# A change to a kernel

A Trainium2 kernel in raw Bass. Each change is traced through the code before it is run; then its result is given, and at the end why.

## The inputs

From the reference program:

~~~python
D_MODEL = 1024
BATCH = 1
SEQ = 256
DEPTH = 2
CTX_LEN = 256
GRID_W = 64
N_BRANCH = 4
BRANCH_W = D_MODEL // N_BRANCH
HEAD_DIM = 64
GDN_HEADS = BRANCH_W // HEAD_DIM
GDN_CHUNK = 64
CONV_K = 5
RET_HEADS = BRANCH_W // HEAD_DIM
RET_CHUNK = 128
GQA_HEADS = BRANCH_W // HEAD_DIM
GQA_KV_HEADS = 2
Q_BLOCK = 128
FNET_GROUPS = 4
FNET_GROUP_DIM = BRANCH_W // FNET_GROUPS
ROPE_THETA = 10000.0
ROPE_FREQS = HEAD_DIM // 4
D_FF = 2816
N_EXPERTS = 8
TOP_K = 2
N_DENSE = (DEPTH + 1) // 2
N_MOE = DEPTH // 2
EPS = 1e-6
A_QKV = 3 * BRANCH_W
A_Z = BRANCH_W
A_AB = 4 * GDN_HEADS
B_W = 4 * BRANCH_W
C_Q = GQA_HEADS * HEAD_DIM
C_KV = 2 * GQA_KV_HEADS * HEAD_DIM
D_W = FNET_GROUPS * FNET_GROUP_DIM
OFF_B = A_QKV + A_Z + A_AB
OFF_C = OFF_B + B_W
OFF_D = OFF_C + C_Q + C_KV
P_IN = OFF_D + D_W
kernel_name = "hybrid_dit_prefix_block"
_drawn_inputs = setup_inputs
def setup_inputs(seed: int = 0) -> dict:
    key = jax.random.key(seed)
    ks = jax.random.split(key, 28)
    f32 = jnp.float32
    D = D_MODEL
    def nrm(k, shape, scale):
        return jax.random.normal(k, shape, f32) * scale
    dt = jnp.exp(jax.random.uniform(ks[10], (DEPTH, 2, GDN_HEADS), f32, math.log(1e-3), math.log(1e-1)))
    ret_base = np.log(-np.log1p(-(2.0 ** (-5.0 - np.arange(RET_HEADS)))))
    return {
        "x": nrm(ks[0], (BATCH, SEQ, D), 1.0),
        "c": nrm(ks[1], (BATCH, D), 1.0),
        "ctx": nrm(ks[2], (BATCH, CTX_LEN, D), 1.0),
        "c_ctx": nrm(ks[3], (D,), 1.0),
        "ada_w": nrm(ks[4], (DEPTH, D, 6 * D), 0.5 * D ** -0.5),
        "ada_b": nrm(ks[5], (DEPTH, 6 * D), 0.02),
        "norm_g": 1.0 + nrm(ks[6], (DEPTH, 4, D), 0.05),
        "w_in": nrm(ks[7], (DEPTH, D, P_IN), D ** -0.5),
        "conv_w": nrm(ks[8], (DEPTH, CONV_K, A_QKV), CONV_K ** -0.5),
        "gdn_a_log": jnp.log(jax.random.uniform(ks[9], (DEPTH, 2, GDN_HEADS), f32, 1.0, 16.0)),
        "gdn_dt_bias": dt + jnp.log(-jnp.expm1(-dt)),
        "gdn_norm_g": 1.0 + nrm(ks[11], (DEPTH, HEAD_DIM), 0.05),
        "ret_log_decay_raw": jnp.asarray(ret_base, dtype=f32) + nrm(ks[12], (DEPTH, 2, RET_HEADS), 0.1),
        "ret_norm_g": 1.0 + nrm(ks[13], (DEPTH, BRANCH_W), 0.05),
        "qk_norm_g": 1.0 + nrm(ks[14], (DEPTH, 2, HEAD_DIM), 0.05),
        "w_branch": nrm(ks[15], (DEPTH, N_BRANCH, BRANCH_W, D), BRANCH_W ** -0.5),
        "w_gate": nrm(ks[16], (DEPTH, N_BRANCH, D, D), D ** -0.5),
        "b_gate": nrm(ks[17], (DEPTH, N_BRANCH, D), 0.02),
        "w_out": nrm(ks[18], (DEPTH, D, D), D ** -0.5),
        "ffn_w1": nrm(ks[19], (N_DENSE, D, D_FF), D ** -0.5),
        "ffn_w3": nrm(ks[20], (N_DENSE, D, D_FF), D ** -0.5),
        "ffn_w2": nrm(ks[21], (N_DENSE, D_FF, D), D_FF ** -0.5),
        "moe_router": nrm(ks[22], (N_MOE, D, N_EXPERTS), D ** -0.5),
        "moe_w1": nrm(ks[23], (N_MOE, N_EXPERTS, D, D_FF), D ** -0.5),
        "moe_w3": nrm(ks[24], (N_MOE, N_EXPERTS, D, D_FF), D ** -0.5),
        "moe_w2": nrm(ks[25], (N_MOE, N_EXPERTS, D_FF, D), D_FF ** -0.5),
    }
def setup_inputs(seed=0):
    import zlib
    import numpy as np
    out = dict(_drawn_inputs(seed))
    spreads = {}
    factors = {'gdn_norm_g': 2.739, 'ret_norm_g': 3.147, 'qk_norm_g': 6.115, 'b_gate': 5.327}
    for name, (base, spread) in spreads.items():
        noise = np.random.default_rng([zlib.crc32(name.encode()), seed]).standard_normal(out[name].shape)
        drawn = base * np.exp(spread * noise) if base else spread * noise
        out[name] = __import__('jax').numpy.asarray(drawn.astype(out[name].dtype))
    for name, factor in factors.items():
        out[name] = (out[name] * factor).astype(out[name].dtype)
    return out
~~~

## The kernel

This version passes the check below. Parts that the changes do not touch are left out, as marked.

~~~python
from collections import namedtuple
from contextlib import ExitStack
import concourse.bass as bass
from concourse import mybir
F32 = mybir.dt.float32
F32R = mybir.dt.float32r
F16 = mybir.dt.float16
I32 = mybir.dt.int32
ACT = mybir.ActivationFunctionType
ALU = mybir.AluOpType
AX = mybir.AxisListType.X
P = 128
D = 1024
KD = D // P
SEQ = 256
TOK = 2 * SEQ
NT = TOK // P
DEPTH = 2
BW = 256
HD = 64
NH = BW // HD
OFF_Z, OFF_AB, OFF_RET, OFF_GQA, OFF_F = 768, 1024, 1040, 2064, 2576
D_FF = 2816
NF = D_FF // P
NE = 8
EPS = 1e-6
CW = 256
MW = 32
# ... lines 29 to 35 left out
CH = 64
HALO = 2
TAPS = 5
C_ID, C_ONE, C_U, C_BU, C_BL, C_BO, C_ROPE, C_FD, C_FT = 0, 128, 256, 384, 512, 640, 768, 896, 1152
# ... lines 40 to 52 left out
A_YT = A_FT + 2 * TOK
A_TR = A_YT + 4 * 2 * TOK
A_END = A_TR + 7168
A_GS = KD * TOK
A_WB = A_GS + 6 * D
# ... lines 58 to 69 stand in the diff
    "gq_sq": 1, "gq_rs": 1, "gq_n": 1, "gq_tp": 4, "gq_T": 4, "gq_s": 16, "gq_max": 16, "gq_e": 16, "gq_pt": 16, "gq_ptc": 16, "gq_o": 16, "gq_on": 16, "gq_yt": 2, "gq_y": 2,
    "rt_oc": 1, "rt_n": 1, "rt_tp": 4, "rt_T": 4, "rt_w": 1, "rt_wm": 8, "rt_wok": 4, "rt_s": 8, "rt_p": 8, "rt_o": 8, "rt_var": 1, "rt_rs": 1, "rt_on": 1, "rt_silu": 1, "rt_yt": 2, "rt_y": 2,
    "cT_mm": 8, "cT_ok": 8, "l2_sq": 1, "l2_rs": 1, "l2_ok": 1, "qk_mm": 4, "qk_ok": 4, "gl_mm": 1, "gl_ok": 1, "gl_e": 1,
    "gd_ng": 2, "gd_D": 4, "gd_E": 4, "gd_Eb": 4, "gd_Em": 1, "gd_kk": 2, "gd_M": 4, "gd_Xp": 2, "gd_Xv": 2, "gd_xt": 4, "gd_XT": 4,
    "gd_A": 4, "gd_R": 1, "gd_q": 2, "gd_k": 1, "qt_mm": 4, "qt_ok": 4,
    "lv_mm1": 20, "lv_T1": 20, "lv_mm2": 20, "lv_X": 20, "u_mm": 4, "u_ok": 4, "w_mm": 2, "w_ok": 2,
    "st_w": 14, "st_v": 14, "st_s": 14, "st_S": 14, "st_o": 16, "st_oc": 8, "st_oa": 8,
# ... lines 77 to 85 stand in the diff
        self.semaphore, self.base, self.raised = semaphore, base, 0
    def __call__(self, n):
# ... lines 88 to 93 left out
def build_program(nc, d, out):
    with ExitStack() as ctx:
# ... lines 96 to 99 left out
        bank = [ctx.enter_context(nc.psum_tensor(f"bank{i}", [P, 512], F32)) for i in range(8)]
# ... lines 101 to 103 left out
        uT = sb("uT", [P, KD, TOK])
        ring = sb("ring", [P, RING, KD * CW])
        arena = sb("arena", [P, A_END])
        colB = sb("colB", [P, 62])
        shift = sb("shift", [P, DEPTH, 2, KD, 2])
        scl = sb("scl", [P, DEPTH, 2, KD, 2])
        gpost = sb("gpost", [P, DEPTH, 2, KD, 2])
        stat = sb("stat", [P, 2, 4 * NT])
        bc = sb("bc", [P, 256 + HD + 2 * HD + 8 + 8 + 8])
# ... lines 113 to 116 left out
        S = sb("S", [P, 2, 2, P])
# ... lines 118 to 120 left out
        rt8 = misc[:, 0:KD * NE].rearrange("p (k e) -> p k e", k=KD)
        iota, pick = misc[:, KD * NE:KD * NE + P], misc[:, KD * NE + P:]
        ident = consts[:, C_ID:C_ID + P]
        ones = consts[:, C_ONE:C_ONE + P]
# ... lines 125 to 130 left out
        def area(at, *shape):
            n = 1
            for x in shape:
                n *= x
            v = arena[:, at:at + n]
            names = "abcd"[:len(shape)]
            if len(shape) == 1:
                return v
            return v.rearrange(f"p ({' '.join(names)}) -> p {' '.join(names)}",
                               **{names[i]: shape[i] for i in range(1, len(shape))})
# ... lines 141 to 154 left out
        GB = area(A_YT, 2, D)
        macc = area(A_YT + 2048, 2, D)
# ... lines 157 to 159 left out
        qtil = area(A_TR + 4096, 2, NT, BW)
        kdec = [area(at, NT, BW) for at in (A_CO + 2048, A_TR + 6144)]
# ... lines 162 to 167 stand in the diff
                    for q in range(2)]
        GB_END = A_YT + 2 * D
        dsp = parts("dsp", arena_at + 4 * GB_END, 3 * D, 3, D)
        x_hi = [nc.alloc_sbuf_tensor_at(f"x_hi{q}", [P, n, TOK], F32R, offset=arena_at + 4 * at)
                for q, (n, at) in enumerate(((6, A_HI), (2, GB_END + 6 * D)))]
        x_lo = nc.alloc_sbuf_tensor_at("x_lo", [P, KD, TOK], F32R, offset=u_at)
        hsp = parts("hsp", arena_at + 4 * A_HI, 3 * TOK, 3, TOK)
# ... lines 175 to 182 left out
        def x_high(k):
            return x_hi[k // 6][:, k % 6, :]
# ... lines 185 to 199 left out
        hid = area(0, NF, TOK)
# ... lines 201 to 215 left out
        misc_in, col_in, c_silu, prm_in = sem("misc_in"), sem("col_in"), sem("c_silu"), [sem("prm0"), sem("prm1")]
# ... lines 217 to 219 left out
        slot_free = sem("slot_free")
# ... lines 221 to 224 left out
            def link(ins):
                n[0] += 1
                ins.then_inc(s, 1)
                eng.wait_ge(s, n[0])
# ... lines 229 to 239 left out
        for l in range(DEPTH):
# ... lines 241 to 255 left out
            if l == 0:
                FFN0 = len(slots)
# ... lines 258 to 293 left out
        class Weights:
            def __init__(self, pe):
                self.pe, self.n = pe, 0
            def take(self):
# ... lines 298 to 303 stand in the diff
            def restore(l):
                sp.wait_ge(*sig[l].m_st(MW))
# ... lines 306 to 310 left out
            for n, (src, shape) in enumerate(slots):
# ... lines 312 to 315 left out
                if n >= RING:
                    sp.wait_ge(slot_free, n - RING + 1)
# ... lines 318 to 320 left out
                if n == WIN_SLOT[1][0] + RING - 1:
                    sp.wait_ge(*sig[0].po_h2(NT))
                    sp.dma_start(h_keep, h[:, 2:4, :]).then_inc(kept, 16)
                if n == 1:
                    sp.dma_start(ident, d["consts"][:, C_ID:C_ID + P]).then_inc(ident_in, 16)
                    sp.dma_start(misc[:, :], d["misc"]).then_inc(misc_in, 16)
                if n == FIRST - 1:
                    sp.dma_start(colB[:, :], d["cols"][0]).then_inc(prm_in[0], 16)
                    sp.dma_start(bc[:, :], d["params"][0].partition_broadcast(P)).then_inc(prm_in[0], 16)
                    sp.dma_start(consts[:, C_ONE:], d["consts"][:, C_ONE:]).then_inc(consts_in, 16)
                    sp.dma_start(halfc[:, :], d["halfc"]).then_inc(consts_in, 16)
            for j in range(LOADS):
                n = MOE0 + j
                sp.wait_ge(slot_free, n - RING + 1)
# ... lines 335 to 337 left out
            for t in range(2):
                sp.wait_ge(*sig[1].po_h2(t + 1))
# ... lines 340 to 342 left out
        def _(pe):
            W = Weights(pe)
            def transpose(dst, src):
                return pe.transpose(dst, src, ident)
            def prenorm_T(g_xs, g_tp, g_ok, tiles):
                pe.wait_ge(*g_xs(len(tiles)))
                for k in range(KD):
                    if k >= 4:
                        pe.wait_ge(*g_ok[k % 2](k // 2 - 1))
# ... lines 352 to 362 stand in the diff
                        at = PER * e
                        for c in range(NF // 2):
# ... lines 365 to 380 left out
                            pe.sem_inc(slot_free, 2)
# ... lines 382 to 506 left out
            for l in range(DEPTH):
# ... lines 508 to 886 left out
                for q in range(MW):
                    g, half = q // 2, q % 2
                    br, b = (3, 2, 1, 0)[g // 4], 4 * (g % 2)
                    pe.wait_ge(*g_wlo(q + 1))
                    if g >= 2 and half == 0:
                        pe.wait_ge(*s.mg_add(2 * g - 2))
# ... lines 893 to 899 left out
                    if half:
                        if g % 4 == 0:
                            pe.wait_ge(branch_in[br], 16 * (l + 1))
                        for m in range(2):
                            c = 2 * (g % 4) + m
                            for k in range(2):
                                mm = pe.matmul(bank[b + 2 + m][:, lo:TOK], wbr[:, (3 - br) % 2, k, P * c:P * (c + 1)],
# ... lines 907 to 936 stand in the diff
                            for m in range(2):
                                n = CW * (k % 4) + P * m
                                for i, (w, x) in enumerate(((0, x_high(k)), (0, x_lo[:, k, :]), (1, x_high(k)))):
                                    mm = pe.matmul(bank[4 * (c % 2) + 2 * j + m][:, :], dsp[w][:, q % 3, n:n + P], x,
                                                   start=(k == 0 and i == 0), stop=(k == KD - 1 and i == 2))
                        mm.then_inc(g_used.up, 1)
                    pe.wait_ge(*s.f_hid(NF))
# ... lines 944 to 950 stand in the diff
                                    mm = pe.matmul(bank[2 * t + hf][:, :], hsp[x][:, f % 3, P * t:P * (t + 1)],
                                                   dsp[w][:, q % 3, 512 * hf:512 * (hf + 1)],
                                                   start=(f == 0 and x == w == 0), stop=(f == NF - 1 and x == 1))
                        mm.then_inc(g_used.up, 1)
                    W.n += 3 * NF // 2
                    pe.wait_ge(*g_used(MW + 3 * NF))
# ... lines 957 to 967 stand in the diff
                    pe.matmul(bank[1][:, 0:NE], tri, msk[:, 0, :], start=True, stop=True)
                    for m, (a, b) in enumerate(((ones, tri), (ones, ones))):
                        c = slice(NE * (m + 1), NE * (m + 2))
                        pe.matmul(bank[1][:, c], a, msk[:, 0, :], start=True, stop=False)
                        mm = pe.matmul(bank[1][:, c], b, msk[:, 1, :], start=False, stop=True)
                    mm.then_inc(s.rlog.up, 1)
# ... lines 974 to 980 left out
        def _(act):
# ... lines 982 to 988 left out
            def ada_copy(u):
                act.wait_ge(slot_free, ADA_SLOT[u] + 1)
                if u >= 2:
                    act.wait_ge(ada_sum, u - 1)
                act.copy(ada_rows[:, u % 2, :], bank[4 + u % 2][:, 0:CW]).then_inc(ada_row, 1)
# ... lines 994 to 1000 left out
            def sparse_experts_act(s):
# ... lines 1002 to 1033 left out
                for e in range(NE):
# ... lines 1035 to 1052 left out
                    act.copy(ysp[0][:, 512:D], bank[5][:, :]).then_inc(a.m_y.up, 1)
                act.wait_ge(*a.f_acc(NE + 1))
            def squares(g, g_h, tiles, at):
                for i, t in enumerate(tiles):
                    act.wait_ge(*g_h(i + 1))
                    square(g, t, i, at)
            def square(g, t, before, at):
# ... lines 1060 to 1067 stand in the diff
                for st in ((0, 1) if len(tiles) == NT else (1,)):
                    ins = act.activation(uT[:, k, SEQ * st:SEQ * (st + 1)], bank[k % 4][:, SEQ * st:SEQ * (st + 1)],
# ... lines 1070 to 1082 stand in the diff
                        if i or hf:
                            act.wait_ge(*g(2 * i + hf))
                        act.activation(area(A_TR + 6144, 512), bank[2 * t + hf][:, :], ACT.Square,
                                       accum_out=stat[:, 1, 2 * t + hf:2 * t + hf + 1]).then_inc(g.up, 1)
            for l in range(DEPTH):
                s = sig[l]
                ctx_out = l < DEPTH - 1
                tiles = list(range(NT)) if ctx_out else [2, 3]
                lo = 0 if ctx_out else SEQ
                g_whi, g_wlo, g_xhi, g_xlo, g_used = s.m_y, s.m_hTs, s.m_sel, s.m_sT, s.m_st
# ... lines 1093 to 1104 left out
                def input_high(k):
                    act.wait_ge(*(s.u_odd if k % 2 else s.u_even)(k // 2 + 1))
# ... lines 1107 to 1123 left out
                for i, c0 in enumerate(c0 for part in WIN[:-1] for c0 in part):
# ... lines 1125 to 1129 left out
                    else:
                        for q in range(2):
# ... lines 1132 to 1140 left out
                            half = b[:, :].rearrange("p (a n) -> p a n", a=2)
# ... lines 1142 to 1145 left out
                            else:
                                per = len(toks) // 2
                                t = toks[per * q]
                                rows, c = (zn, 0) if c0 == OFF_Z else (gqn, c0 - OFF_GQA)
# ... lines 1150 to 1190 left out
                for n, (t, hh) in enumerate(work):
# ... lines 1192 to 1195 left out
                    act.activation(Pb[:, n % 2, 0:keys], bank[n % 2][:, 0:keys], ACT.Exp, bias=small[:, n:n + 1],
                                   scale=HD ** -0.5, accum_out=small[:, 16 + n:17 + n]).then_inc(s.gq_e.up, 1)
# ... lines 1198 to 1275 left out
                for c in range(2):
                    act.wait_ge(*s.gdy_tp(c + 1))
                    act.copy(yT[:, 0, c, lo:TOK], bank[c][:, lo:TOK]).then_inc(s.gdy_ok.up, 1)
# ... lines 1279 to 1282 left out
                def gate(n):
                    br, c = (3, 2, 1, 0)[n // KD], n % KD
                    act.wait_ge(*s.mg_mm(n + 1))
                    if n >= 2:
                        act.wait_ge(*s.mg_add(n - 1))
                    act.activation(area(A_TR, 2, TOK)[:, n % 2, lo:TOK], bank[4 * (n // 2 % 2) + n % 2][:, lo:TOK], ACT.Sigmoid,
                                   bias=colB[:, V_BG + 8 * br + c:V_BG + 8 * br + c + 1]).then_inc(s.mg_sig.up, 1)
# ... lines 1290 to 1294 left out
                for q in range(MW):
# ... lines 1296 to 1299 left out
                    act.copy(gsp[0][:, q % 3, :], half_slot(GATES[l], q)).then_inc(g_whi.up, 1)
                    if q % 2 == 0 and q >= 4:
                        gate(q - 4)
# ... lines 1303 to 1334 stand in the diff
                                act.wait_ge(*g_used(MW + 2 * NF))
                            act.wait_ge(*s.f_hid(f + 1))
                            act.copy(hsp[0][:, f % 3, :], hid[:, f, :]).then_inc(g_xhi.up, 1)
                        if q % 4 == 2 and 6 <= q < 2 * NF + 4:
                            c = (q - 6) // 4
                            act.wait_ge(*g_used(MW + 4 * c + 4))
# ... lines 1341 to 1347 left out
                else:
# ... lines 1349 to 1356 left out
                    for t in range(2):
                        if t:
                            act.wait_ge(*s.po_sq2(t))
                        act.activation(area(A_TR + 6144, D), macc[:, t, :], ACT.Square,
                                       accum_out=stat[:, 1, 10 + t:11 + t]).then_inc(s.po_sq2.up, 1)
                    root(stat[:, 1, 10:12], s.po_ss2, s.po_rs2)
        @block.gpsimd
        def _(pool):
            link = linker(pool, pool_chain)
            for l in range(DEPTH):
                s = sig[l]
                ctx_out = l < DEPTH - 1
# ... lines 1369 to 1422 left out
        def _(v):
# ... lines 1424 to 1426 left out
            def mean_eps(x, n, g_ready):
                v.tensor_scalar(x, x, 1.0 / n, EPS, ALU.mult, ALU.add).then_inc(g_ready.up, 1)
            def inverse(x, g_done):
                v.wait_ge(*g_done(1))
                link(v.reciprocal(x, x))
            def normalise(g_sq, g_ss, g_rs, g_xs, tiles, at):
                v.wait_ge(*g_sq(len(tiles)))
                x = stat[:, 0, at + tiles[0]:at + NT]
                mean_eps(x, D, g_ss)
                inverse(x, g_rs)
                for t in tiles:
                    v.tensor_scalar(xs[:, t, :], h[:, t, :], stat[:, 0, at + t:at + t + 1], None, ALU.mult).then_inc(g_xs.up, 1)
            def evacuate(l, sub, g_tp, g_ok, tiles, k):
                v.wait_ge(*g_tp(k + 1))
                for st in ((0, 1) if len(tiles) == NT else (1,)):
                    ins = v.tensor_scalar(uT[:, k, SEQ * st:SEQ * (st + 1)], bank[k % 4][:, SEQ * st:SEQ * (st + 1)],
# ... lines 1443 to 1451 stand in the diff
                    return x.unsqueeze(2).to_broadcast([P, KD, 2])
                bias = per_stream(ada_col[:, l, KD * part:KD * (part + 1)])
                gain = per_stream(ada_col[:, l, 48 + KD * (2 * sub + (what == 2)):48 + KD * (2 * sub + (what == 2) + 1)])
                rows = rows.rearrange("p (k a) -> p k a", a=2)
                dst = (shift, scl, gpost)[what][:, l, sub]
                if what == 0:
                    return v.tensor_tensor(dst, rows, bias, ALU.add)
                raw = mod_raw[:, l, part - 1]
                link(v.tensor_tensor(raw, rows, bias, ALU.add))
# ... lines 1461 to 1475 stand in the diff
                v.wait_ge(*g_sq(2 * nt))
                ss = stat[:, 1, 0:8].rearrange("p (t a) -> p t a", a=2)
                x = stat[:, 1, 8 + t0:12]
                link(v.tensor_tensor(x, ss[:, t0:NT, 0], ss[:, t0:NT, 1], ALU.add))
                mean_eps(x, D, g_ss)
                inverse(x, g_rs)
                v.wait_ge(*g_gb(nt))
                for t in tiles:
                    for hf in range(2):
                        c = slice(512 * hf, 512 * (hf + 1))
                        link(v.scalar_tensor_tensor(area(A_TR + 512 * hf, 512), bank[2 * t + hf][:, :],
                                                    stat[:, 1, 8 + t:9 + t], GB[:, t // 2, c], ALU.mult, ALU.mult))
                        ins = v.tensor_tensor(h[:, t, c], h[:, t, c], area(A_TR + 512 * hf, 512), ALU.add)
                    ins.then_inc(g_h.up, 1)
# ... lines 1490 to 1597 left out
            for l in range(DEPTH):
# ... lines 1599 to 1917 left out
                v.sem_inc(s.gdy_n.up, 1)
                def merge(n):
# ... lines 1920 to 1927 left out
                    ins.then_inc(s.mg_add.up, 1)
                for q in range(MW):
                    v.wait_ge(*g_whi(q + 1))
                    v.tensor_tensor(gsp[1][:, q % 3, :], half_slot(GATES[l], q), gsp[0][:, q % 3, :],
                                    ALU.subtract).then_inc(g_wlo.up, 1)
                    if q % 2:
                        v.wait_ge(*g_wlo(q + 1))
                        v.sem_inc(slot_free, 1)
# ... lines 1936 to 1972 stand in the diff
                                v.wait_ge(*s.f_sil(f + 1))
                                v.tensor_tensor(hid[:, f, :], sil0[:, f % 2, :], bank[4 * (c % 2) + 2 + f % 2][:, :],
                                                ALU.mult).then_inc(s.f_hid.up, 1)
                    post_add(s.po_sq2, s.po_ss2, s.po_rs2, s.gb_ok2, s.po_h2, tiles)
                    continue
                v.wait_ge(*s.rlog(1))
                lg, pick1, pick2, msk, t_a, t_b = (route[:, i] for i in range(6))
# ... lines 1980 to 1983 left out
                def first_max(scores, m, pick):
                    link(v.tensor_reduce(m, scores, AX, ALU.max))
                    link(v.tensor_tensor(t_a, scores, along(m), ALU.is_equal))
                    link(v.scalar_tensor_tensor(t_b, idx, float(-NE), t_a, ALU.add, ALU.mult))
# ... lines 1988 to 1994 stand in the diff
                link(v.scalar_tensor_tensor(lg, pick1, -3.0e38, lg, ALU.mult, ALU.add))
                first_max(lg, m2, pick2)
                link(v.tensor_tensor(e2, m2, m1, ALU.subtract))
                v.sem_inc(s.rcomb.up, 1)
# ... lines 1999 to 2002 left out
                link(v.tensor_tensor(msk, pick1, pick2, ALU.add))
                v.sem_inc(s.rcomb.up, 1)
                link(v.tensor_tensor(pick1, pick1, along(rr), ALU.mult))
# ... lines 2006 to 2012 stand in the diff
                link(v.memset(rank[:, :, NE:NE + 1], -1.0))
                link(v.tensor_reduce(m1[:, 0:1], bank[1][:, 2 * NE:3 * NE], AX, ALU.max))
                link(v.tensor_scalar(crowded[:, :], m1[:, 0:1], float(P), None, ALU.is_gt))
                v.sem_inc(s.f_hid.semaphore, 2)
                v.sem_inc(s.f_acc.semaphore, 1)
                v.sem_inc(s.rcomb.up, 1)
                dense = v.value_load(crowded[0:1, 0:1], min_val=0, max_val=1)
                with v.If(dense):
                    dense_experts_dve(s, sil)
                    v.sem_inc(dve_chain, 1)
                with v.Else():
                    sparse_experts_dve(again)
                v.wait_ge(*s.po_sq2(2))
                mean_eps(stat[:, 1, 10:12], D, s.po_ss2)
                inverse(stat[:, 1, 10:12], s.po_rs2)
                v.wait_ge(*s.gb_ok2(2))
                for t in range(2):
                    link(v.scalar_tensor_tensor(area(A_TR + D * t, D), macc[:, t, :], stat[:, 1, 10 + t:11 + t], GB[:, 1, :],
                                                ALU.mult, ALU.mult))
                    v.tensor_tensor(h[:, 2 + t, :], h[:, 2 + t, :], area(A_TR + D * t, D), ALU.add).then_inc(s.po_h2.up, 1)
# ... lines 2033 to 2077 left out
def vector_tiles(inputs, iota, pick):
# ... lines 2079 to 2085 left out
    cols = [np.concatenate([columns(inputs[name][l]) for name in ("b_gate", "conv_w")], axis=1) for l in range(DEPTH)]
    params = [np.concatenate([np.asarray(inputs[name][l]).reshape(-1) for name in
# ... lines 2088 to 2107 left out
    up = np.stack([columns(a["ffn_w1"][0]), columns(a["ffn_w3"][0])], axis=1).reshape(NF, P, KD * CW)
# ... lines 2109 to 2131 left out
~~~

## The check

Each version is built for the chip and then run in the instruction-level simulator with its race detector on. The run must end, and the outputs must be finite and agree with the reference within bounds. A version can fail by a data race, a semaphore race, a deadlock, NaN or inf, wrong values, a read of memory that it has not written, or a refusal by the build. The simulator fills memory that was never written with NaN and refuses most reads of bytes that still belong to an earlier tile. The race detector takes semaphore waits and drains, with what follows from them, as order. Queue order serves between TensorE's matmuls and transposes, except in the row-tile case below; on another engine it does not order a compute instruction's write after an earlier compute instruction's read, whatever the distance. It also counts as data races, when nothing orders them, two engines on one PSUM bank and 32-partition quadrant, reads included; two matmuls from different row tiles of one tiling mode into one bank and quadrant; and two Pool instructions in which different Q7 cores both read or both write the same 16 partitions, the cores being counted from each operand's start partition. A wait on an engine's compute instruction covers its earlier compute instructions. Most reads of SBUF or PSUM bytes last written under another tensor's name are refused, padding included.

## Change 1, to the kernel above

~~~diff
--- before.py
+++ after.py
@@ -58,12 +58,12 @@
 A_HI = NF * TOK
 V_BG, V_CONV = 0, 32
 REUSED = ("gq_s", "gq_max", "gq_e", "gq_pt", "gq_ptc", "gq_o", "gq_on")
-FOLLOWS = {"ssq2": "ssq1", "rms2": "rms1", "rs2": "rs1", "xs2": "xs1", "tp2": "tp1", "v_even": "u_even", "v_odd": "u_odd",
+FOLLOWS = {"ssq2": "ssq1", "rms2": "gd_XT", "rs2": "qk_mm", "po_ss1": "qk_ok", "po_rs1": "rt_wok", "xs2": "xs1", "tp2": "tp1", "v_even": "u_even", "v_odd": "u_odd",
            "rt_tp": "gq_tp", "rt_T": "gq_T", "rt_yt": "gq_yt", "rt_y": "gq_y", "rt_rs": "gq_rs",
            "u_mm": "gd_D", "u_ok": "gd_E", "qt_mm": "gd_M", "qt_ok": "gd_Eb", "gd_A": "gd_xt", "w_ok": "gd_ng", "w_mm": "gd_Xv"}
 SIGNALS = {
     "ssq1": 4, "rms1": 1, "rs1": 1, "xs1": 4, "tp1": 8, "u_even": 4, "u_odd": 4,
-    "ssq2": 4, "rms2": 1, "rs2": 1, "xs2": 4, "tp2": 8, "v_even": 4, "v_odd": 4,
+    "ssq2": 4, "rms2": 4, "rs2": 4, "xs2": 4, "tp2": 8, "v_even": 4, "v_odd": 4,
     "x_hi": 8, "x_lo": 8, "w_hi": 22, "w_lo": 22, "w_used": 14, "ab_mm": 1, "ab_cp": 1,
     "pad_ok": 1, "win_mm": 23, "win_ok": 23, "conv_ok": 1, "silu_ok": 6, "ab_x": 1, "prm_e": 1, "ab_e": 1, "ab_ok": 1,
     "fn_mm1": 4, "fn_c": 4, "fn_mm2": 2, "fn_ok": 2,
@@ -77,9 +77,9 @@
     "z_silu": 1, "gdy_sq": 1, "gdy_rs": 1, "gdy_n": 1, "gdy_tp": 2, "gdy_ok": 2,
     "mg_mm": 32, "mg_sig": 32, "mg_add": 32,
     "gb_d1": 4, "gb_m1": 4, "gb_ok1": 4, "gb_d2": 4, "gb_m2": 4, "gb_ok2": 4,
-    "po_mm": 1, "po_sq1": 8, "po_ss1": 1, "po_rs1": 1, "po_h1": 4, "po_sq2": 8, "po_ss2": 1, "po_rs2": 1, "po_h2": 4,
+    "po_mm": 4, "po_sq1": 8, "po_ss1": 4, "po_rs1": 4, "po_h1": 4, "po_sq2": 8, "po_ss2": 1, "po_rs2": 1, "po_h2": 4,
     "f_mm": 0, "f_sil": 22, "f_hid": 22, "f_out": 1, "f_acc": 0, "rlog": 0, "rcomb": 0,
-    "m_hTs": 98, "m_y": 98, "m_sel": 30, "m_st": 98, "m_sT": 30, "y_low": 0,
+    "m_hTs": 98, "m_y": 98, "m_sel": 38, "m_st": 98, "m_sT": 38, "y_low": 0,
 }
 class Signal:
     def __init__(self, semaphore, base):
@@ -162,6 +162,8 @@
         decay_to = gs[:, 11, :, :].rearrange("p t n -> p (t n)").rearrange("p (c t x) -> p c t x", c=2, t=NT)
         xs, junk = area(A_TR, NT, D), area(A_TR + 4096, D)
         accT = area(A_CI, KD, TOK)
+        xs2, tmp2, GB1 = area(A_GS, NT, D), area(A_GS + NT * D, 2, 512), area(A_GS + (NT + 1) * D, 2, D)
+        diag = area(A_TR + 5120, 4, 512)
         arena_at, u_at = nc.lookup_mloc(arena).addr, nc.lookup_mloc(uT).addr
         def parts(name, at, words, *shape):
             return [nc.alloc_sbuf_tensor_at(f"{name}_{'hl'[q]}", [P, *shape], F32R, offset=at + 4 * words * q)
@@ -298,6 +300,14 @@
                 n, self.n = self.n, self.n + 1
                 self.pe.wait_ge(slot_full[n % RING], 16 * (n // RING + 1))
                 return slot_view(n, slots[n][1])
+        PARTS = ([[0, 1], [2, 3]], [[2], [3]])
+        def part_banks(l, g):
+            return 2 * len(PARTS[l][g]) * g
+        def part_rows(l, g, b):
+            n = len(PARTS[l][g])
+            return [(4 // n * b + q, slice(P * n * q, P * n * (q + 1))) for q in range(4 // n)]
+        def part_columns(l, g):
+            return slice(P * PARTS[l][g][0], P * (PARTS[l][g][-1] + 1))
         block = ctx.enter_context(nc.Block())
         @block.sync
         def _(sp):
@@ -352,11 +362,10 @@
                     for t in tiles:
                         last = transpose(bank[k % 4][:, P * t:P * (t + 1)], xs[:, t, P * k:P * (k + 1)])
                     last.then_inc(g_tp.up, 1)
-            def gate_rows(g_d, g_m, g_ok, streams):
+            def gate_rows(g_d, g_m, first, streams):
                 for n in range(2 * len(streams)):
                     pe.wait_ge(*g_d(n + 1))
-                    pe.matmul(bank[4 + n][:, :], ones, area(A_TR + 5120 + 512 * (n % 2), 512),
-                              start=True, stop=True).then_inc(g_m.up, 1)
+                    pe.matmul(bank[first + n][:, :], ones, diag[:, n], start=True, stop=True).then_inc(g_m.up, 1)
             def dense_experts_pe(s):
                 with pe.Fori(0, NE // 2) as i:
                     for e in range(2):
@@ -907,30 +916,65 @@
                                                yT[:, br, k, lo:TOK], start=(k == 0), stop=(k == 1))
                             mm.then_inc(s.mg_mm.up, 1)
                 W.n = GATES[l] + MW // 2
+                streams = [0, 1] if ctx_out else [1]
+                pe.wait_ge(*s.mg_add(MW - 2))
+                gate_rows(s.gb_d1, s.gb_m1, 0, streams)
                 pe.wait_ge(*s.mg_add(MW))
-                gate_rows(s.gb_d1, s.gb_m1, s.gb_ok1, [0, 1] if ctx_out else [1])
-                pe.wait_ge(*s.gb_ok1(4 if ctx_out else 2))
-                for j in range(4):
-                    w = W.take()
-                    for t in tiles:
+                pe.wait_ge(*s.gb_ok1(2 * len(streams)))
+                w_out = [W.take() for j in range(4)]
+                def output_rows(t, some):
+                    for j in some:
                         for k in range(KD):
                             mm = pe.matmul(bank[2 * t + j // 2][:, CW * (j % 2):CW * (j % 2 + 1)],
-                                           accT[:, k, P * t:P * (t + 1)], w[:, k, :], start=(k == 0), stop=(k == KD - 1))
-                    mm.then_inc(slot_free, 1)
-                pe.wait_ge(slot_free, W.n)
-                pe.sem_inc(s.po_mm.up, 1)
-                pe.wait_ge(*s.po_h1(len(tiles)))
-                gate_rows(s.gb_d2, s.gb_m2, s.gb_ok2, [0, 1] if ctx_out else [1])
-                pe.wait_ge(*s.gb_ok2(2 * (2 if ctx_out else 1)))
-                prenorm_T(s.xs2, s.tp2, (s.v_even, s.v_odd), tiles)
-                pe.wait_ge(*s.v_even(4))
-                pe.wait_ge(*s.v_odd(4))
+                                           accT[:, k, P * t:P * (t + 1)], w_out[j][:, k, :], start=(k == 0), stop=(k == KD - 1))
+                    if j == 3:
+                        mm.then_inc(s.po_mm.up, 1)
+                def normalised_T(g):
+                    some = PARTS[l][g]
+                    pe.wait_ge(*s.xs2((g + 1) * len(some)))
+                    for b in range(2 * len(some)):
+                        for k, c in part_rows(l, g, b):
+                            for i, t in enumerate(some):
+                                mm = transpose(bank[part_banks(l, g) + b][:, c.start + P * i:c.start + P * (i + 1)],
+                                               xs2[:, t, P * k:P * (k + 1)])
+                        mm.then_inc(s.tp2.up, 1)
+                for t in tiles[:-1]:
+                    output_rows(t, range(4))
+                if ctx_out:
+                    normalised_T(0)
+                    output_rows(3, range(4))
+                else:
+                    output_rows(3, range(3))
+                    normalised_T(0)
+                    output_rows(3, [3])
+                pe.wait_ge(*s.po_mm(len(tiles)))
+                pe.sem_inc(slot_free, 4)
+                if ctx_out:
+                    pe.wait_ge(*s.v_even(2))
+                    pe.wait_ge(*s.v_odd(2))
+                else:
+                    pe.wait_ge(*s.po_h1(1))
+                gate_rows(s.gb_d2, s.gb_m2, 0 if ctx_out else 4, streams)
+                if not ctx_out:
+                    pe.wait_ge(*s.v_even(1))
+                    pe.wait_ge(*s.v_odd(1))
+                    pe.wait_ge(*s.po_h1(2))
+                def router_logits(t):
+                    for k in range(KD):
+                        mm = pe.matmul(bank[6][:, NE * t:NE * (t + 1)], uT[:, k, SEQ + P * t:SEQ + P * (t + 1)],
+                                       rt8[:, k, :], start=(k == 0), stop=(k == KD - 1))
+                    return mm
+                if not ctx_out:
+                    router_logits(0)
+                normalised_T(1)
+                if ctx_out:
+                    pe.wait_ge(*s.gb_ok2(4))
                 if ctx_out:
                     for q in range(2 * NF):
                         c, j, half = q // 4, q // 2 % 2, q % 2
                         pe.wait_ge(*g_wlo(MW + q + 1))
                         if c == 0:
-                            pe.wait_ge(*g_xlo(4 * half + 4))
+                            pe.wait_ge(*g_xlo(KD + 4 * half + 4))
                         if c >= 2 and q % 4 == 0:
                             pe.wait_ge(*s.f_hid(2 * c - 2))
                         for k in range(4 * half, 4 * half + 4):
@@ -944,7 +988,7 @@
                     for f in range(NF):
                         q = 2 * NF + f
                         pe.wait_ge(*g_wlo(MW + q + 1))
-                        pe.wait_ge(*g_xlo(KD + f + 1))
+                        pe.wait_ge(*g_xlo(2 * KD + f + 1))
                         for t in range(NT):
                             for x, w in ((0, 0), (0, 1), (1, 0)):
                                 for hf in range(2):
@@ -957,11 +1001,9 @@
                     pe.sem_inc(s.f_out.up, 1)
                     pe.wait_ge(*s.po_h2(2))
                 else:
-                    for t in range(2):
-                        for k in range(KD):
-                            mm = pe.matmul(bank[0][:, NE * t:NE * (t + 1)], uT[:, k, SEQ + P * t:SEQ + P * (t + 1)],
-                                           rt8[:, k, :], start=(k == 0), stop=(k == KD - 1))
-                    mm.then_inc(s.rlog.up, 1)
+                    pe.wait_ge(*s.v_even(2))
+                    pe.wait_ge(*s.v_odd(2))
+                    router_logits(1).then_inc(s.rlog.up, 1)
                     pe.wait_ge(*s.rcomb(1))
                     pe.wait_ge(*s.rcomb(3))
                     msk = route[:, 3]
@@ -1060,8 +1102,8 @@
                 if before:
                     act.wait_ge(*g(before))
                 act.activation(junk, h[:, t, :], ACT.Square, accum_out=stat[:, 0, at + t:at + t + 1]).then_inc(g.up, 1)
-            def root(x, g_ready, g_done):
-                act.wait_ge(*g_ready(1))
+            def root(x, g_ready, g_done, n=1):
+                act.wait_ge(*g_ready(n))
                 act.activation(x, x, ACT.Sqrt).then_inc(g_done.up, 1)
             def evacuate(l, sub, g_tp, g_ok, tiles, k):
                 act.wait_ge(*g_tp(k + 1))
@@ -1070,13 +1112,10 @@
                                          ACT.Identity, scale=scl[:, l, sub, k, 1 - st:2 - st],
                                          bias=shift[:, l, sub, k, 1 - st:2 - st])
                 ins.then_inc(g_ok.up, 1)
-            def prenorm_evac(l, sub, g_tp, g_ok, tiles):
-                for k in range(1, KD, 2):
-                    evacuate(l, sub, g_tp, g_ok, tiles, k)
-            def gate_rows(g_m, g_ok, streams):
+            def gate_rows(g_m, g_ok, rows, first, streams):
                 for n in range(2 * len(streams)):
                     act.wait_ge(*g_m(n + 1))
-                    act.copy(GB[:, streams[n // 2], 512 * (n % 2):512 * (n % 2 + 1)], bank[4 + n][:, :]).then_inc(g_ok.up, 1)
+                    act.copy(rows[:, streams[n // 2], 512 * (n % 2):512 * (n % 2 + 1)], bank[first + n][:, :]).then_inc(g_ok.up, 1)
             def post_squares(g, l, tiles):
                 for i, t in enumerate(tiles):
                     for hf in range(2):
@@ -1303,32 +1342,63 @@
                         gate(q - 3)
                 for n in range(MW - 4, MW):
                     gate(n)
-                gate_rows(s.gb_m1, s.gb_ok1, [0, 1] if ctx_out else [1])
-                act.wait_ge(*s.po_mm(1))
-                post_squares(s.po_sq1, l, tiles)
-                root(stat[:, 1, 8 + tiles[0]:12], s.po_ss1, s.po_rs1)
-                squares(s.ssq2, s.po_h1, tiles, 4)
-                root(stat[:, 0, 4 + tiles[0]:4 + NT], s.rms2, s.rs2)
-                gate_rows(s.gb_m2, s.gb_ok2, [0, 1] if ctx_out else [1])
-                prenorm_evac(l, 1, s.tp2, s.v_odd, tiles)
-                if l == 0:
-                    act.wait_ge(*s.v_odd(4))
-                    act.wait_ge(*s.v_even(4))
-                    act.dma_start(colB[:, :], d["cols"][1]).then_inc(prm_in[1], 16)
-                    act.dma_start(bc[:, :], d["params"][1].partition_broadcast(P)).then_inc(prm_in[1], 16)
-                sil = area(A_TR, 2, TOK)
+                streams = [0, 1] if ctx_out else [1]
+                gate_rows(s.gb_m1, s.gb_ok1, GB1, 0, streams)
+                scratch = xs2[:, 3, :]
+                def post_tile(i, t):
+                    act.wait_ge(*s.po_mm(i + 1))
+                    for hf in range(2):
+                        if i or hf:
+                            act.wait_ge(*s.po_sq1(2 * i + hf))
+                        act.activation(scratch[:, 0:512], bank[2 * t + hf][:, :], ACT.Square,
+                                       accum_out=stat[:, 1, 2 * t + hf:2 * t + hf + 1]).then_inc(s.po_sq1.up, 1)
+                def norm_tile(i, t):
+                    root(stat[:, 1, 8 + t:9 + t], s.po_ss1, s.po_rs1, i + 1)
+                    act.wait_ge(*s.po_h1(i + 1))
+                    act.wait_ge(*s.po_sq1(2 * i + 2))
+                    if i:
+                        act.wait_ge(*s.ssq2(i))
+                    act.activation(scratch, h[:, t, :], ACT.Square, accum_out=stat[:, 0, 4 + t:5 + t]).then_inc(s.ssq2.up, 1)
+                    root(stat[:, 0, 4 + t:5 + t], s.rms2, s.rs2, i + 1)
+                def modulate_part(g):
+                    n, st = len(PARTS[l][g]), PARTS[l][g][0] // 2
+                    for b in range(1, 2 * n, 2):
+                        act.wait_ge(*s.tp2(2 * n * g + b + 1))
+                        for k, c in part_rows(l, g, b):
+                            ins = act.activation(uT[:, k, part_columns(l, g)], bank[part_banks(l, g) + b][:, c], ACT.Identity,
+                                                 scale=scl[:, l, 1, k, 1 - st:2 - st], bias=shift[:, l, 1, k, 1 - st:2 - st])
+                        ins.then_inc(s.v_odd.up, 1)
                 if ctx_out:
-                    def ffn_high(half):
-                        for k in range(4 * half, 4 * half + 4):
-                            act.copy(x_high(k), uT[:, k, :]).then_inc(g_xhi.up, 1)
-                    ffn_high(0)
-                    for q in range(3 * NF):
+                    def ffn_high(g):
+                        for k in range(KD):
+                            b = k // 2
+                            act.wait_ge(*(s.v_odd if b % 2 else s.v_even)(2 * g + b // 2 + 1))
+                            act.copy(x_high(k)[:, part_columns(l, g)], uT[:, k, part_columns(l, g)]).then_inc(g_xhi.up, 1)
+                    def ffn_weight(q):
                         act.wait_ge(slot_full[(FFN0 + q // 2) % RING], 16 * ((FFN0 + q // 2) // RING + 1))
                         if q >= 3:
                             act.wait_ge(*g_used(MW + q - 2))
                         act.copy(dsp[0][:, q % 3, :], half_slot(FFN0, q)).then_inc(g_whi.up, 1)
-                        if q == 0:
-                            ffn_high(1)
+                for i, t in enumerate(tiles):
+                    post_tile(i, t)
+                    if i == 2:
+                        modulate_part(0)
+                    norm_tile(i, t)
+                    if i == 2:
+                        ffn_high(0)
+                        ffn_weight(0)
+                        ffn_weight(1)
+                    if i == 0 and not ctx_out:
+                        modulate_part(0)
+                gate_rows(s.gb_m2, s.gb_ok2, GB, 0 if ctx_out else 4, streams)
+                modulate_part(1)
+                sil = area(A_TR, 2, TOK)
+                if ctx_out:
+                    ffn_high(1)
+                    act.dma_start(colB[:, :], d["cols"][1]).then_inc(prm_in[1], 16)
+                    act.dma_start(bc[:, :], d["params"][1].partition_broadcast(P)).then_inc(prm_in[1], 16)
+                    for q in range(2, 3 * NF):
+                        ffn_weight(q)
                         f = q - 2 * NF
                         if f >= 0:
                             if f == 0:
@@ -1443,9 +1513,6 @@
                                           scl[:, l, sub, k, 1 - st:2 - st], shift[:, l, sub, k, 1 - st:2 - st],
                                           ALU.mult, ALU.add)
                 ins.then_inc(g_ok.up, 1)
-            def modulate(l, sub, g_tp, g_ok, tiles):
-                for k in range(0, KD, 2):
-                    evacuate(l, sub, g_tp, g_ok, tiles, k)
             def modulation(l, part, rows):
                 sub, what = part // 3, part % 3
                 def per_stream(x):
@@ -1461,15 +1528,12 @@
                 if what == 1:
                     return v.scalar_tensor_tensor(dst, raw, 1.0, gain, ALU.add, ALU.mult)
                 return v.tensor_tensor(dst, raw, gain, ALU.mult)
-            def gate_diag(l, sub, g_d, g_m, streams):
+            def gate_diag(l, sub, g_d, streams):
                 for n in range(2 * len(streams)):
-                    if n >= 2:
-                        v.wait_ge(*g_m(n - 1))
                     st = streams[n // 2]
                     for q in range(4):
                         k = 4 * (n % 2) + q
-                        ins = v.tensor_scalar(area(A_TR + 5120 + 512 * (n % 2), 4, P)[:, q], ident,
-                                              gpost[:, l, sub, k, 1 - st:2 - st], None, ALU.mult)
+                        ins = v.tensor_scalar(diag[:, n, P * q:P * (q + 1)], ident, gpost[:, l, sub, k, 1 - st:2 - st], None, ALU.mult)
                     ins.then_inc(g_d.up, 1)
             def post_add(g_sq, g_ss, g_rs, g_gb, g_h, tiles):
                 t0, nt = tiles[0], len(tiles)
@@ -1936,37 +2000,81 @@
                     if q % 2 == 0 and q >= 4:
                         merge(q - 4)
                         merge(q - 3)
+                    if q == MW - 6:
+                        gate_diag(l, 0, s.gb_d1, streams)
                 for n in range(MW - 4, MW):
                     merge(n)
-                gate_diag(l, 0, s.gb_d1, s.gb_m1, streams)
+                v.wait_ge(*s.gb_m1(2 * len(streams)))
+                gate_diag(l, 1, s.gb_d2, streams)
+                if l:
+                    link(v.memset(macc[:, :, :], 0.0))
+                v.wait_ge(*s.gb_ok1(2 * len(streams)))
                 v.wait_ge(h_back, 48 if l else 32)
-                post_add(s.po_sq1, s.po_ss1, s.po_rs1, s.gb_ok1, s.po_h1, tiles)
-                gate_diag(l, 1, s.gb_d2, s.gb_m2, streams)
-                normalise(s.ssq2, s.rms2, s.rs2, s.xs2, tiles, 4)
-                modulate(l, 1, s.tp2, s.v_even, tiles)
-                sil = area(A_TR, 2, TOK)
+                def post_tile(i, t):
+                    v.wait_ge(*s.po_sq1(2 * i + 2))
+                    x = stat[:, 1, 8 + t:9 + t]
+                    link(v.tensor_tensor(x, stat[:, 1, 2 * t:2 * t + 1], stat[:, 1, 2 * t + 1:2 * t + 2], ALU.add))
+                    mean_eps(x, D, s.po_ss1)
+                    v.wait_ge(*s.po_rs1(i + 1))
+                    link(v.reciprocal(x, x))
+                    for hf in range(2):
+                        c = slice(512 * hf, 512 * (hf + 1))
+                        link(v.scalar_tensor_tensor(tmp2[:, hf], bank[2 * t + hf][:, :], x, GB1[:, t // 2, c], ALU.mult, ALU.mult))
+                        ins = v.tensor_tensor(h[:, t, c], h[:, t, c], tmp2[:, hf], ALU.add)
+                    ins.then_inc(s.po_h1.up, 1)
+                def norm_tile(i, t):
+                    v.wait_ge(*s.ssq2(i + 1))
+                    x = stat[:, 0, 4 + t:5 + t]
+                    mean_eps(x, D, s.rms2)
+                    v.wait_ge(*s.rs2(i + 1))
+                    link(v.reciprocal(x, x))
+                    v.tensor_scalar(xs2[:, t, :], h[:, t, :], x, None, ALU.mult).then_inc(s.xs2.up, 1)
+                def modulate_part(g):
+                    n, st = len(PARTS[l][g]), PARTS[l][g][0] // 2
+                    for b in range(0, 2 * n, 2):
+                        v.wait_ge(*s.tp2(2 * n * g + b + 1))
+                        for k, c in part_rows(l, g, b):
+                            ins = v.tensor_scalar(uT[:, k, part_columns(l, g)], bank[part_banks(l, g) + b][:, c],
+                                                  scl[:, l, 1, k, 1 - st:2 - st], shift[:, l, 1, k, 1 - st:2 - st], ALU.mult, ALU.add)
+                        ins.then_inc(s.v_even.up, 1)
                 if ctx_out:
-                    def ffn_low(half):
-                        for k in range(4 * half, 4 * half + 4):
-                            v.wait_ge(*g_xhi(k + 1))
-                            v.tensor_tensor(x_lo[:, k, :], uT[:, k, :], x_high(k), ALU.subtract).then_inc(g_xlo.up, 1)
-                    v.wait_ge(*s.v_even(4))
-                    v.wait_ge(*s.v_odd(4))
-                    ffn_low(0)
-                    for q in range(3 * NF):
+                    def ffn_low(g):
+                        for k in range(KD):
+                            v.wait_ge(*g_xhi(KD * g + k + 1))
+                            v.tensor_tensor(x_lo[:, k, part_columns(l, g)], uT[:, k, part_columns(l, g)],
+                                            x_high(k)[:, part_columns(l, g)], ALU.subtract).then_inc(g_xlo.up, 1)
+                    def ffn_weight(q):
                         v.wait_ge(*g_whi(MW + q + 1))
                         v.tensor_tensor(dsp[1][:, q % 3, :], half_slot(FFN0, q), dsp[0][:, q % 3, :],
                                         ALU.subtract).then_inc(g_wlo.up, 1)
-                        if q == 0:
-                            ffn_low(1)
+                        if q % 2:
+                            v.wait_ge(*g_wlo(MW + q + 1))
+                            if q > 1:
+                                v.sem_inc(slot_free, 1)
+                for i, t in enumerate(tiles):
+                    post_tile(i, t)
+                    if i == 2:
+                        modulate_part(0)
+                    norm_tile(i, t)
+                    if i == 2:
+                        ffn_low(0)
+                        ffn_weight(0)
+                        ffn_weight(1)
+                    if i == 0 and not ctx_out:
+                        modulate_part(0)
+                modulate_part(1)
+                sil = area(A_TR, 2, TOK)
+                if ctx_out:
+                    ffn_low(1)
+                    v.wait_ge(slot_free, FFN0)
+                    v.sem_inc(slot_free, 1)
+                    for q in range(2, 3 * NF):
+                        ffn_weight(q)
                         f = q - 2 * NF
                         if f >= 0:
-                            v.wait_ge(*g_xhi(KD + f + 1))
+                            v.wait_ge(*g_xhi(2 * KD + f + 1))
                             v.tensor_tensor(hsp[1][:, f % 3, :], hid[:, f, :], hsp[0][:, f % 3, :],
                                             ALU.subtract).then_inc(g_xlo.up, 1)
-                        if q % 2:
-                            v.wait_ge(*g_wlo(MW + q + 1))
-                            v.sem_inc(slot_free, 1)
                         if q % 4 == 2 and 6 <= q < 2 * NF + 4:
                             c = (q - 6) // 4
                             for f in (2 * c, 2 * c + 1):
@@ -1988,7 +2096,7 @@
                     link(v.tensor_reduce(mi, t_b, AX, ALU.min))
                     link(v.tensor_scalar(mi, mi, float(NE), None, ALU.add))
                     link(v.tensor_tensor(pick, idx, along(mi), ALU.is_equal))
-                link(v.tensor_copy(lg, bank[0][:, 0:2 * NE].rearrange("p (t e) -> p t e", t=2)))
+                link(v.tensor_copy(lg, bank[6][:, 0:2 * NE].rearrange("p (t e) -> p t e", t=2)))
                 first_max(lg, m1, pick1)
                 link(v.tensor_scalar(t_a, pick1, -1.0, 1.0, ALU.mult, ALU.add))
                 link(v.tensor_tensor(lg, lg, t_a, ALU.mult))
@@ -2006,7 +2114,6 @@
                 link(v.tensor_tensor(pick2, pick2, along(e2), ALU.mult))
                 link(v.memset(comb[:, :, 0:1], 0.0))
                 link(v.tensor_tensor(comb[:, :, 1:NE + 1], pick1, pick2, ALU.add))
-                link(v.memset(macc[:, :, :], 0.0))
                 v.wait_ge(*s.rlog(2))
                 link(v.tensor_tensor(rank[:, :, 0:NE], bank[1][:, 0:2 * NE].rearrange("p (t e) -> p t e", t=2), msk, ALU.mult))
                 link(v.tensor_scalar(rank[:, :, 0:NE], rank[:, :, 0:NE], -1.0, None, ALU.add))
~~~

### Trace

1. Diff in order.
 - FOLLOWS/SIGNALS: `rms2`, `rs2`, `po_ss1`, `po_rs1` get new leaders; `po_mm` becomes 4, `m_sel`/`m_sT` 38.
 - Views: `xs2`, `tmp2`, `GB1`, `diag`.
 - Helpers `PARTS`, `part_banks`, `part_rows`, `part_columns`.
 - PE: gate rows start at a chosen bank, `w_out` is taken four at once, output goes tile by tile, transposes come in two parts, and router logits move to bank 6.
 - ACT: per-tile squares, roots, modulation, `ffn_high(g)`, early `ffn_weight(0/1)`, later colB/bc DMAs.
 - DVE: the mirror of ACT, `gate_diag` at q == 26, an earlier macc memset, and a deferred slot_free increment.

2. Space. A_GS = 4096, so xs2 is words 4096–8192, tmp2 8192–9216 and GB1 9216–11264. A_HI = 11264, so `x_hi[0]` (6·512) is 11264–14336 and touches GB1 without overlap. dsp runs from A_YT+2048 for 6144 words, which is A_TR−2048 to A_TR+4096. `x_hi[1]` is A_TR+4096–5120 and diag is A_TR+5120–7168. All are disjoint. accT sits at A_CI, whose line is left out; `A_GS = KD * TOK` fits an accT at 0–4096, but this is not shown.

3. Are gsp and wbr still read when GB1, xs2 or tmp2 are written? ACT writes GB1 after `g_m(n + 1)`. Those matmuls follow all merge matmuls on PE, and matmuls complete in program order. xs2 is first written after `po_mm(1)` and tmp2 after `po_sq1`, later still. Closed.

4. PE `gate_rows(s.gb_d1, s.gb_m1, 0, streams)` after `mg_add(MW - 2)`: g = 14 uses banks 0–3 and g = 15 uses 4–7. mg_add(30) covers n = 28, 29, so banks 0–3 are free. Output then waits mg_add(32) and gb_ok1, which frees all eight.

5. diag written at q == 26: qtil and kdec once lay there. Their PE readers precede the gate matmuls already waited on through merges, and the sigmoid area is A_TR–A_TR+1024. The merge scratch lines are left out. The second `gate_diag` waits `gb_m1(2 * len(streams))`, so the diag reads are over. Those four slices no longer need the removed g_m wait.

6. Layer 0, tiles 0–3. PE writes banks 2t, 2t+1. ACT squares them, DVE waits `po_sq1(2 * i + 2)`, so the two engines never read one bank together. Part 0 transposes into banks 0–3 after xs2(2), which follows all reads for tiles 0 and 1. `part_rows` for n = 2: b = 3 gives k = 6, 7 in columns 0:256 and 256:512. DVE takes b = 0, 2 and ACT takes 1, 3. The tp2 waits are 1, 3 and 2, 4, then 5, 7 and 6, 8, against 8 increments. Gate rows 2 take banks 0–3 after v_even(2) and v_odd(2); part 1 takes banks 4–7 after xs2(4). Matches.

7. Can layer 0 deadlock at i == 2? DVE post_tile(2) waits po_rs1(3), which ACT gives after its modulate_part(0). That needs tp2(4), which needs only xs2(2) from DVE tile 1. PE then runs output_rows(3) with no wait on either. ACT's `ffn_weight(0)` waits for slot FFN0. Even if the ring had only four slots, PE's `sem_inc(slot_free, 4)` would let it load, and that increment depends only on po_mm(4). No cycle.

8. slot_free: DVE frees 16 gate slots, PE adds 4 after po_mm, and the count reaches FFN0. DVE waits `slot_free, FFN0` before its deferred increment for q = 1; then q = 3, 5, … add one each. The order is fixed and no slot is freed early.

9. ACT scratch is xs2[:,3]. Inside a tile, po_sq1 waits separate the writes. Between norm_tile(i) and post_tile(i+1) there is no direct ssq2 wait, yet `root(..., s.rms2, s.rs2, i + 1)` waits for DVE, which had waited ssq2(i+1). DVE writes xs2[:,3] only after the last ssq2. tmp2 reuse on DVE: the ssq2 wait comes from ACT after po_h1(i+1), covering the earlier read. Both close by transitivity.

10. x_lo and uT share bytes. For g = 0, k = 7, ACT waits v_odd(2), copies, and DVE waits g_xhi(8) before overwriting columns 0:256. Columns 256:512 are then written as uT by part 1 and read under that name. For g = 1 the waits reach v_even(4), v_odd(4), g_xhi(16). PE waits g_xlo(KD+4), then KD+8; with half 1 done, banks 4–7 are free for c = 1. The final tally 16+22 = 38 agrees with the constant. gb_ok2(4) frees banks 0–3.

11. colB/bc DMAs: the removed explicit v_odd(4)/v_even(4) waits reappear inside `ffn_high(1)` (k = 4 and 7) before the DMA.

12. Layer 1. Tile 2 goes to banks 4, 5 and tile 3 to 6, 7. Part 0 goes to banks 0, 1 after xs2(1); gb_ok1(2) freed them. Bank 7's j = 3 group starts after the j = 2 group has ended, so `first_mm` clearing bits harms no open sum, as the Trainium skill states of zero regions (PSUM page). Gate rows 2 use banks 4, 5 after po_h1(1). router_logits(0) uses bank 6 after po_h1(2), with uT columns 256:384, all eight k covered by v_even(1) and v_odd(1). Part 1 uses banks 2, 3. router_logits(1) waits v_even(2), v_odd(2).

13. The removed gb_ok2 wait on PE in layer 1: are banks 4, 5 still being read by ACT when the experts start? ACT runs `gate_rows(s.gb_m2...)` before modulate_part(1), and PE waits v_odd(2), a later ACT instruction, which covers the copies. Bank 1 for `tri` was released by v_odd(1).

14. The macc memset now happens early, at A_YT+2048–A_TR. yT readers finished before gb_m1, GB is A_YT–A_YT+2048, and no printed write lands on macc between.

15. Semaphores: rms2, rs2, po_ss1, po_rs1 each rise once per tile, 4 in layer 0, matching the declared counts, so layer 1 bases hold. The leaders gd_XT, qk_mm, qk_ok, rt_wok have count 4 and belong to phases over before merging. `rms2` stands before `gd_XT` in SIGNALS, whereas earlier followers stand after their leaders; the lines that build the table are left out, so nothing is concluded. Removed helpers `modulate` and `prenorm_evac` have no printed caller remaining. `streams` on DVE was already used there by the old call.

16. Weighing: no printed line gives a race, a missed wait or a cycle. The riskiest new access is ACT's and DVE's writing of scratch, xs2 and x_hi while PE still reads accT for tile 3. It closes by address if accT is 0–4096, as `A_GS = KD * TOK` suggests. Overwriting uT by x_lo in halves is next, closed by `g_xhi(KD * g + k + 1)`. The forecast is that the version will pass.

Verdict before the run: it passes the check (chance of passing: 79 in 100).

### Result

The version passed the check. It also gave the right result on a Trainium2 chip.

## Why change 1 passed

A near version failed with a data race:

~~~text
RaceCondition: Single-core race (core 0)
WRITE(ring) without proper synchronization with prior op READ(ring) which is PE instruction #4006, but this WRITE is only synchronized with PE instructions through #4005. The current op is SDMA packets on HWDGE queue of SP (qSPDynamicHW) engines 0,1,2,3,4,5,6,7,8,9,10,11,12,13,14,15 (#90 on engine 0).
Prior Instruction I-5459 :  PE Matmult out=[dt.float32@bank6_set:[[512, 128], [1, 256]]] in=[dt.float32@ring_set+8192:[[12288, 128], [1, 256]], dt.float32@arena_set+384:[[25648, 128], [1, 128]]] start_tensor_calc=True stop_tensor_calc=False tile_size=(128, 128) tile_position=(0, 0) 
[cut]
~~~

From that version to this one:

~~~diff
--- before.py
+++ after.py
@@ -2050,5 +2050,6 @@
                         if q % 2:
                             v.wait_ge(*g_wlo(MW + q + 1))
-                            v.sem_inc(slot_free, 1)
+                            if q > 1:
+                                v.sem_inc(slot_free, 1)
                 for i, t in enumerate(tiles):
                     post_tile(i, t)
@@ -2066,4 +2067,6 @@
                 if ctx_out:
                     ffn_low(1)
+                    v.wait_ge(slot_free, FFN0)
+                    v.sem_inc(slot_free, 1)
                     for q in range(2, 3 * NF):
                         ffn_weight(q)
~~~

The place most easily broken is `slot_free`, one count raised by PE and DVE in turn. In layer 0, before PE's `pe.sem_inc(slot_free, 4)`, it stands at `FFN0` − 4. DVE now runs `ffn_weight(1)` at i == 2, while PE may still be in `output_rows(3, range(4))`.

In the near version that call also raised the count, to `FFN0` − 3. This meets SP's `sp.wait_ge(slot_free, n - RING + 1)` for n = `FFN0` + 2, whose slot is the one `w_out[0]` occupies. The message fits: a partition step of 12288 over 2048 gives six ring slots, offset 8192 is slot 4, and the PE read has bank 6, 256 columns from 0 and arena offset 384. That is tile 3, j = 0, k = 0. SP's load was not ordered after it.

Here `if q > 1:` withholds that increment. DVE adds it after `v.wait_ge(slot_free, FFN0)`, which only PE's four can satisfy, and those follow `pe.wait_ge(*s.po_mm(len(tiles)))`. The rule comes from the code: SP reads the count as slots freed in load order, so an increment for a later slot must not precede those for earlier ones.

The trace in hindsight. The forecast was right. Step 8 decided it: it takes the count to `FFN0`, then the held-back DVE increment, and states that no slot is freed early. It does not spell out that one early increment would release the slot of `w_out[0]` to SP, and step 16 ranks other accesses as riskier.

Steps 2 and 16 leaned on the left-out position of accT, steps 3 and 5 on left-out placements and scratch, and step 15 on the left-out table builder. The pass settles for the checker that none of these produced a race, a wrong base or a stale read.

To carry over. When work that frees a ring slot is moved ahead of another engine's release of earlier slots on the same count, evaluate the loader's wait with that one early increment and see whose slot it overwrites.
